# A change to a kernel

A Trainium2 kernel in Tile. Each change is traced through the code before it is run; then its result is given, and at the end why.

## The inputs

From the reference program:

~~~python
D_MODEL = 2048
BATCH = 1
SEQ = 256
DEPTH = 2
CHUNK = 64
Q_BLOCK = 128
EPS = 1e-6
CONV_WIDTH = 4
ML_HEADS = 4
ML_DV = D_MODEL // ML_HEADS
ML_DK = ML_DV // 2
ML_WIDTH = ML_HEADS * ML_DV
SSM_HEAD_DIM = 64
SSM_WIDTH = D_MODEL
SSM_HEADS = SSM_WIDTH // SSM_HEAD_DIM
SSM_GROUPS = 4
SSM_STATE = 128
SSM_CONV_CH = SSM_WIDTH + 2 * SSM_GROUPS * SSM_STATE
ATT_HEADS = D_MODEL // 128
ATT_HEAD_DIM = 128
ATT_WIDTH = ATT_HEADS * ATT_HEAD_DIM
KV_RANK = 512
IDX_HEADS = 16
IDX_DIM = 64
TOPK_MAX = 256
REL_BUCKETS = 32
REL_MAX_DIST = 128
GDN_QK_HEADS = D_MODEL // 128
GDN_V_HEADS = 2 * GDN_QK_HEADS
GDN_HEAD_DIM = 128
GDN_QK_WIDTH = GDN_QK_HEADS * GDN_HEAD_DIM
GDN_V_WIDTH = GDN_V_HEADS * GDN_HEAD_DIM
GDN_CONV_CH = 2 * GDN_QK_WIDTH + GDN_V_WIDTH
SPLIT_AB = (ML_HEADS * ML_DK, ML_HEADS * ML_DK, ML_WIDTH, ML_WIDTH, ML_WIDTH, ML_HEADS, ML_HEADS,
            SSM_WIDTH, SSM_CONV_CH, SSM_HEADS)
IN_AB = sum(SPLIT_AB)
OUT_AB = ML_WIDTH + SSM_WIDTH
~~~

The reference program's inputs, by name, type and shape:

~~~text
x: float32 [1, 256, 2048]
rel_bias: float32 [32, 16]
ab_norm: float32 [1, 2048]
ab_w_in: float32 [1, 2048, 13352]
ab_ml_b_i: float32 [1, 4]
ab_ml_b_f: float32 [1, 4]
ab_ml_norm: float32 [1, 2048]
ab_ssm_conv_w: float32 [1, 4, 3072]
ab_ssm_conv_b: float32 [1, 3072]
ab_ssm_dt_bias: float32 [1, 32]
ab_ssm_a_log: float32 [1, 32]
ab_ssm_d: float32 [1, 32]
ab_ssm_norm: float32 [1, 2048]
ab_w_out: float32 [1, 4096, 2048]
cd_norm: float32 [1, 2048]
cd_w_in: float32 [1, 2048, 18064]
cd_kv_norm: float32 [1, 512]
cd_w_uk: float32 [1, 512, 16, 128]
cd_w_uv: float32 [1, 512, 16, 128]
cd_gdn_conv_w: float32 [1, 4, 8192]
cd_gdn_dt_bias: float32 [1, 32]
cd_gdn_a_log: float32 [1, 32]
cd_gdn_norm: float32 [1, 128]
cd_w_out: float32 [1, 6144, 2048]
final_norm: float32 [2048]
~~~

## The kernel

This version passes the check below. Parts that the changes do not touch are left out, as marked.

~~~python
from contextlib import ExitStack
import concourse.bass as bass
import concourse.tile as tile
from concourse import mybir
from concourse.masks import make_identity
from concourse._compat import with_exitstack
F32 = mybir.dt.float32
F32R = mybir.dt.float32r
I32 = mybir.dt.int32
AF = mybir.ActivationFunctionType
OP = mybir.AluOpType
PSUM = bass.MemoryType.PSUM
DRAM = bass.MemoryType.DRAM
T = 256
D = 2048
EPS = 1e-6
AQ, AK, AV, AO, AZ, AI, AFG, AZB, AXBC, ADT = 0, 1024, 2048, 4096, 6144, 8192, 8196, 8200, 10248, 13320
# ... lines 18 to 22 left out
KG, WR, WS = 4, 3, 2
PAD, SHIFT = 64, {"h": (8, 24), "c": (32, 48), "u": (0, 0)}
# ... lines 25 to 31 left out
def rel_segments():
    def bucket(r):
        n = abs(r)
        b = n if n < REL_EXACT else REL_EXACT - 1 + sum(n >= f for f in LARGE_FROM)
        return b + (REL_HALF if r > 0 else 0)
    segs = []
    for i in range(383):
# ... lines 39 to 41 left out
        else:
            segs.append([i, i + 1, b])
    return segs
@with_exitstack
def trunk(ctx, tc, x, rel_bias, ab_norm, ab_w_in, ab_ml_b_i, ab_ml_b_f, ab_ml_norm, ab_ssm_conv_w,
# ... lines 47 to 50 left out
    V, A, G = nc.vector, nc.scalar, nc.gpsimd
    ticking = []
    class PE:
        @staticmethod
        def matmul(*args, **kw):
            return held(nc.tensor.matmul(*args, **kw))
        @staticmethod
        def transpose(*args, **kw):
            return held(nc.tensor.transpose(*args, **kw))
    def held(ins):
        return tc.keep_in_program_order(ins) if ticking else ins
    x, out = x[0], out[0]
    ab_w_in, ab_w_out, cd_w_in, cd_w_out = ab_w_in[0], ab_w_out[0], cd_w_in[0], cd_w_out[0]
    w_uk = cd_w_uk[0].rearrange("r h d -> r (h d)")
    w_uv = cd_w_uv[0].rearrange("r h d -> r (h d)")
    cp = ctx.enter_context(tc.tile_pool(name="cp", bufs=1))
    wp = ctx.enter_context(tc.tile_pool(name="wp", bufs=3))
    ps = ctx.enter_context(tc.tile_pool(name="ps", bufs=4, space=PSUM))
# ... lines 69 to 77 stand in the diff
    V.memset(tri, 1.0)
    G.affine_select(tri[:, 0:128], tri[:, 0:128], pattern=[[1, 128]], compare_op=OP.is_ge, fill=0.0, base=0, channel_multiplier=-1)
    ones = tri[:, 128:256]
    def mx(name):
        return ps.tile([128, 512], F32, name=name, tag="mx")
    def transpose(dst, src):
        PE.transpose(dst, src, ident[:src.shape[0], :src.shape[0]])
    def columns(name, vecs, pool=None, queue=nc.sync):
        n = sum(r for _, r in vecs)
        col = (pool or cp).tile([128, n], F32, name=name)
        done = 0
        while done < n:
            m = min(128, n - done)
            raw = wp.tile([128, 512], F32, name=name + "_raw", tag="cy", bufs=2)[:, 0:128]
            at = 0
            for v, r in vecs:
                lo, hi = max(at, done), min(at + r, done + m)
                if lo < hi:
                    queue.dma_start(raw[lo - done:hi - done], v[lo - at:hi - at])
                at += r
            pt = mx(name + "_ps")
            transpose(pt[:, :m], raw[:m])
            V.tensor_copy(col[:, done:done + m], pt[:, :m])
            done += m
# ... lines 102 to 110 stand in the diff
        q = wp.tile([128, 32], F32, name="nrq", tag="nrq", bufs=1)[:p, :n]
        V.tensor_scalar(v, src, scalar1=scale, scalar2=EPS, op0=OP.mult, op1=OP.add)
        V.tensor_scalar(q.bitcast(I32), v.bitcast(I32), scalar1=1, scalar2=None, op0=OP.logical_shift_right)
        V.tensor_scalar(dst.bitcast(I32), q.bitcast(I32), scalar1=-1, scalar2=0x5F3759DF, op0=OP.mult, op1=OP.add)
        for _ in range(3):
# ... lines 116 to 121 stand in the diff
            if next(gen, "end") == "end":
                bg.remove(gen)
    def drain(gen):
        for _ in gen:
            pass
        bg.remove(gen)
    steps = []
    scaling = {"gen": iter(()), "done": 8, "wait": None}
    def scaled_to(n):
        while scaling["done"] < n:
            next(scaling["gen"], None)
            scaling["done"] += 1
    def tick():
        if scaling["wait"] is not None and scaling["done"] < 8:
            scaling["wait"] -= 1
            if scaling["wait"] <= 0:
                scaled_to(scaling["done"] + 1)
                scaling["wait"] = 2
        ticking.append(True)
        if steps and next(steps[0], "end") == "end":
            steps.pop(0)
        ticking.clear()
    def lag(n):
        for _ in range(n):
            yield
    def flush():
        while steps:
# ... lines 149 to 181 stand in the diff
            w = load_w(src, r0 + g * 128, KG, [(c0, n, 0)], n, shift)
            if g + KG == nk:
                order = [(k, t) for t in range(2) for k in range(KG)]
# ... lines 185 to 195 stand in the diff
        pts = [ps.tile([128, 512], F32, name=f"pf{b}", tag="pt") for b in range((nb + 1) // 2)]
# ... lines 197 to 204 stand in the diff
                xt, i = X[g + k]
                if xt is hT and not raw:
                    scaled_to(i // 2 + 1)
                bs = slice(b * 128, b * 128 + 128)
                pt = pts[b // 2][:, b % 2 * 256:b % 2 * 256 + 256]
                PE.matmul(pt, wh[:, k, bs], xt[:, i, 0:256], start=g + k == 0 and b % 2 == 0, stop=False)
                PE.matmul(pt, wh[:, k, bs], xt[:, i, 256:512], start=False, stop=False)
                PE.matmul(pt, wl[:, k, bs], xt[:, i, 0:256], start=False, stop=last and k == m - 1 and (b % 2 == 1 or b == nb - 1))
                if at % nb == nb - 1:
                    tick()
        return pts
    def to_unit(pt, unit, k0, nk, gains):
        src = pt[:, :nk * 256].rearrange("p (k t) -> p k t", k=nk)
        if gains is None or len(gains) == 1:
            hi, lo = unit[:, k0:k0 + nk, 0:256], unit[:, k0:k0 + nk, 256:512]
            if gains is None:
                A.copy(hi, src)
                V.tensor_tensor(lo, src, hi.bitcast(F32), op=OP.subtract)
            else:
                A.activation(hi, src, AF.Copy, scale=gains[0])
                V.scalar_tensor_tensor(lo, src, gains[0], hi.bitcast(F32), op0=OP.mult, op1=OP.subtract)
        else:
            for i in range(nk):
                hi, lo = unit[:, k0 + i, 0:256], unit[:, k0 + i, 256:512]
                A.activation(hi, src[:, i], AF.Copy, scale=gains[i])
                V.scalar_tensor_tensor(lo, src[:, i], gains[i], hi.bitcast(F32), op0=OP.mult, op1=OP.subtract)
    def turning(y, unit, k0, nk, gains):
        for i in range(0, nk, 2):
            pt = mx("turn")
            for j in range(2):
                for t in range(2):
                    transpose(pt[:, j * 256 + t * 128:j * 256 + t * 128 + 128], y[:, t, (i + j) * 128:(i + j) * 128 + 128])
            g = gains if gains is None or len(gains) == 1 else gains[i:i + 2]
            to_unit(pt, unit, k0 + i, 2, g)
            yield
# ... lines 240 to 246 stand in the diff
        dg = pool.tile([128, 2, 128], F32, name="dg", tag="dg")
        rb = pool.tile([128, 256], F32, name="rb", tag="rb")
        xg = [pool.tile([128, 8, 256], F32, name=f"xg{i}", tag=tag) for i, tag in enumerate(("Dt", "KD"))]
        def split(i):
            both, part = slice(i * 2, i * 2 + 2), xg[i // 4][:, i % 4 * 2:i % 4 * 2 + 2]
            A.copy(hT[:, both, 0:256], part)
            V.tensor_tensor(hT[:, both, 256:512], part, hT[:, both, 0:256].bitcast(F32), op=OP.subtract)
        def turned(i):
            pt = mx("xt")
            for j in range(2):
                k = i * 2 + j
                for t in range(2):
                    transpose(pt[:, j * 256 + t * 128:j * 256 + t * 128 + 128], xr[:, t, k * 128:k * 128 + 128])
                src, dst, g = pt[:, j * 256:j * 256 + 256], xg[k // 8][:, k % 8], gain[:, k:k + 1]
                if j == 0:
                    A.activation(dst, src, AF.Copy, scale=g)
                else:
                    V.tensor_scalar(dst, src, scalar1=g, scalar2=None, op0=OP.mult)
            split(i)
        def squares(c):
            xc = xr[:, :, c * 512:c * 512 + 512]
            junk = wp.tile([128, 512], F32, name="junk", tag="cy", bufs=2)
            A.activation(junk, xc[:, 0], AF.Square, accum_out=ss[:, 0, c:c + 1])
            junk2 = wp.tile([128, 512], F32, name="junk2", tag="cy", bufs=2)
            V.scalar_tensor_tensor(junk2, xc[:, 1], 1.0, xc[:, 1], op0=OP.mult, op1=OP.mult, accum_out=ss[:, 1, c:c + 1])
        def root():
            V.tensor_reduce(s1, ss, axis=mybir.AxisListType.X, op=OP.add)
            rsqrt(rs, s1, 1.0 / D)
            for t in range(2):
                V.tensor_scalar(dg[:, t], ident, scalar1=rs[:, t:t + 1], scalar2=None, op0=OP.mult)
        def factor():
            yield from lag(at)
            rbp = mx("rbp")
            for t in range(2):
                PE.matmul(rbp[:, t * 128:t * 128 + 128], ones, dg[:, t], start=True, stop=True)
            A.copy(rb, rbp[:, 0:256])
        def rescaled():
            for i in range(8):
                both = xg[i // 4][:, i % 4 * 2:i % 4 * 2 + 2]
                V.tensor_tensor(both, both, rb.unsqueeze(1).to_broadcast([128, 2, 256]), op=OP.mult)
# ... lines 287 to 321 stand in the diff
        q = pool.tile([128, n], F32, name="l1q", tag=tag + "q")[:p]
        A.activation(e, z, AF.Abs)
        A.activation(e, e, AF.Exp, scale=-1.0)
        V.tensor_scalar(q, e, scalar1=2.0, scalar2=None, op0=OP.add)
        V.reciprocal(q, q)
        V.tensor_tensor(e, e, q, op=OP.mult)
        V.tensor_tensor(q, e, e, op=OP.mult)
        V.tensor_scalar(dst, q, scalar1=1.0 / 17, scalar2=None, op0=OP.mult)
        for c in (15, 13, 11, 9, 7, 5, 3):
# ... lines 331 to 370 stand in the diff
        V.tensor_scalar(gcol[:, G_ML:G_ML + 16], gcol[:, G_ML:G_ML + 16], scalar1=0.25, scalar2=None, op0=OP.mult)
        V.tensor_scalar(gcol[:, G_SSM:G_SSM + 16], gcol[:, G_SSM:G_SSM + 16], scalar1=0.5, scalar2=None, op0=OP.mult)
        V.tensor_scalar(gcol[:, G_GDN:G_GDN + 1], gcol[:, G_GDN:G_GDN + 1], scalar1=0.5, scalar2=None, op0=OP.mult)
        xconv = taps[0]
        bi = mp.tile([4, 1], F32, name="bi")
        nc.sync.dma_start(bi, ab_ml_b_i.rearrange("a n -> n a"))
        gbias, nea = [mp.tile([128, 36], F32, name=n) for n in ("gbias", "neab")]
# ... lines 378 to 384 stand in the diff
        RT = mp.tile([128, 2, 128], F32, name="RT")
        R2T = mp.tile([128, 2, 128], F32, name="R2T")
        enm = mp.tile([128, 2, 4], F32, name="enm")
# ... lines 388 to 396 stand in the diff
        bytok = lambda r: r.rearrange("p (t c) -> p t c", t=2)
        V.tensor_scalar(R[0:4], R[0:4], scalar1=bi, scalar2=None, op0=OP.add)
        za, lg = [gt.tile([128, 72], F32, name=n) for n in ("za", "lg")]
        V.tensor_tensor(bytok(za), bytok(pt[:, 0:128])[:, :, 28:64], gbias.unsqueeze(1).to_broadcast([128, 2, 36]), op=OP.add)
        V.tensor_scalar(bytok(za)[:, :, 0:4], bytok(za)[:, :, 0:4], scalar1=-1.0, scalar2=None, op0=OP.mult)
        log1p_exp_neg_abs(lg, za, gt, "ab")
        V.tensor_scalar(za, za, scalar1=0.0, scalar2=0.5, op0=OP.max, op1=OP.mult)
        V.tensor_tensor(za, za, lg, op=OP.add)
        V.tensor_scalar(RT[:, :, 32:64], bytok(za)[:, :, 4:36], scalar1=2.0, scalar2=None, op0=OP.mult)
        V.tensor_tensor(RT[:, :, 64:100], bytok(za), nea.unsqueeze(1).to_broadcast([128, 2, 36]), op=OP.mult)
        cums = mx("cums")
        for r0, c0, n in ((0, 64, 4), (32, 68, 32)):
            PE.matmul(cums[r0:r0 + n, 0:256], RT[:, 0, c0:c0 + n], tri, start=True, stop=False)
            PE.matmul(cums[r0:r0 + n, 128:256], RT[:, 1, c0:c0 + n], tri[:, 0:128], start=False, stop=True)
        R2 = gt.tile([128, 256], F32, name="R2")
        V.memset(R2, 0.0)
        V.tensor_tensor(R2[0:4], R[0:4], cums[0:4, 0:256], op=OP.subtract)
# ... lines 414 to 425 left out
        V.tensor_tensor(brow, cums[0:4, 0:256], crow, op=OP.add)
# ... lines 427 to 431 left out
        pt = mx("R2Tp")
        for t in range(2):
            transpose(pt[:, t * 128:t * 128 + 128], R2[:, t * 128:t * 128 + 128])
        V.tensor_copy(R2T, pt[:, 0:256].rearrange("p (t c) -> p t c", t=2))
        V.tensor_scalar(enm, R2T[:, :, 64:68], scalar1=-1.0, scalar2=88.0, op0=OP.mult, op1=OP.min)
# ... lines 437 to 446 stand in the diff
            def decays(g):
                cbm = sp.tile([128, 2, 128], F32, name="cbm", tag="cbm")
                cbo = sp.tile([128, 128], F32, name="cbo", tag="cbo", bufs=2)
                f = sp.tile([128, 2, 8], F32, name="f", tag="f", bufs=2)
                pt = mx("cbp")
                PE.matmul(pt[:, 0:256], BC[:, g, 0:128], BC[:, 4 + g], start=True, stop=True)
                PE.matmul(pt[:, 256:384], BC[:, g, 128:256], BC[:, 4 + g, 128:256], start=True, stop=True)
# ... lines 454 to 459 left out
                A.activation(cbo, pt[:, 128:256], AF.Copy, scale=0.25)
                heads8 = slice(32 + g * 8, 40 + g * 8)
                V.tensor_tensor(f[:, 0], Ab[:, :, 127], R2T[:, 0, heads8], op=OP.subtract)
                V.tensor_tensor(f[:, 1], R2T[:, 1, heads8], Ab[:, :, 127], op=OP.subtract)
                V.tensor_scalar(f, f, scalar1=0.0, scalar2=None, op0=OP.min)
                A.activation(f, f, AF.Exp)
                V.tensor_tensor(f[:, 0], f[:, 0], RT[:, 0, heads8], op=OP.mult)
                for h in range(8):
                    for c in range(2):
                        ab = Ab[:, h, c * 128:c * 128 + 128]
                        V.tensor_scalar(ab, ab, scalar1=R2T[:, c, 32 + g * 8 + h:33 + g * 8 + h], scalar2=0.0, op0=OP.subtract, op1=OP.min)
                    if h % 4 == 3:
                        A.activation(Ab[:, h - 3:h + 1], Ab[:, h - 3:h + 1], AF.Exp)
# ... lines 473 to 479 left out
            def heads(g, xf, zb, gated):
                xs = sp.tile([128, 2, 512], F32, name="xs", tag="xs")
# ... lines 482 to 516 left out
                ss = sp.tile([128, 2], F32, name="sss", tag="sss")
                rs = sp.tile([128, 2], F32, name="srs", tag="srs")
# ... lines 519 to 524 left out
                if g % 2 == 0:
                    units_b.append(yp.tile([128, 8, 512], F32R, name=f"ub{g // 2}", tag="u"))
# ... lines 527 to 530 left out
            for g in range(4):
# ... lines 532 to 534 left out
                for b in range(2):
                    xf.append(sp.tile([128, 512], F32, name="xf", tag="xf", bufs=2))
# ... lines 537 to 548 left out
        with tc.tile_pool(name="lp", bufs=1) as lp:
            ended = []
            def memory(h, qk, now):
                E = lp.tile([128, 384], F32, name="E", tag="E")
# ... lines 553 to 556 left out
                kq = mx("kq")
# ... lines 558 to 581 left out
                ss = lp.tile([128, 2], F32, name="lss", tag="lss", bufs=2)
                for t in range(2):
# ... lines 584 to 589 left out
                    junk = lp.tile([128, 512], F32, name="ljunk", tag="ljunk")
# ... lines 591 to 593 left out
                rs = lp.tile([128, 2], F32, name="lrs", tag="lrs", bufs=2)
# ... lines 595 to 607 left out
                if h % 2 == 0:
                    units_a.append(yp.tile([128, 8, 512], F32R, name=f"ua{h // 2}", tag="u"))
# ... lines 610 to 613 left out
            rb = mp.tile([32, 16], F32, name="rb")
# ... lines 615 to 625 left out
            for h in range(4):
                pts = proj_feat(ab_w_in, 0, X, [(AQ + h * 256, 256, 0), (AK + h * 256, 256, 256)])
                qk = lp.tile([128, 4, 256], F32, name="qk", tag="qk", bufs=2)
                for b in range(2):
                    A.copy(qk[:, b * 2:b * 2 + 2].rearrange("p b t -> p (b t)"), pts[b])
                now = {}
                steps.append(memory(h, qk, now))
                pts = proj_tok(ab_w_in, 0, X, AV + h * 512)
                v = lp.tile([128, 2, 512], F32, name="v", tag="v", bufs=2)
                A.copy(v[:, 0], pts[0])
                V.tensor_copy(v[:, 1], pts[1])
                now["v"] = v
                pts = proj_tok(ab_w_in, 0, X, AO + h * 512)
# ... lines 639 to 641 left out
                for t in range(2):
                    A.activation(og[:, t], pts[t], AF.Tanh, scale=0.5)
                now["o"] = og
                pts = proj_tok(ab_w_in, 0, X, AZ + h * 512)
# ... lines 646 to 656 left out
            gconv = columns("gconv", [(rows(cd_gdn_conv_w[0, i]), 64) for i in range(4)])
# ... lines 658 to 660 left out
    if stop == "ab":
        nc.sync.dma_start(out.rearrange("(t p) d -> p t d", p=128), xr)
        return
    with ExitStack() as st:
# ... lines 665 to 671 stand in the diff
        Dd = dp.tile([128, 32, 256], F32, name="Dd")
        KDd = dp.tile([32, 2, 128, 128], F32, name="KDd")
        Wd = dp.tile([128, 64, 64], F32, name="Wd")
# ... lines 675 to 679 left out
        iqT = kq.tile([128, 8, 256], F32, name="iqT")
        for i in range(2):
            pts = proj_feat(cd_w_in, 0, X, [(CIQ + i * 512, 512, 0)], raw=i == 0)
            for b in range(2):
                dst = iqT[:, i * 4 + b * 2:i * 4 + b * 2 + 2]
                if i == 0:
                    V.tensor_tensor(dst, pair(pts[b]), rb.unsqueeze(1).to_broadcast([128, 2, 256]), op=OP.mult)
                else:
                    A.copy(dst, pair(pts[b]))
            flush()
        dtb, nea = [kq.tile([128, 32], F32, name=n) for n in ("dtb", "nea")]
        for dst, src in ((dtb, cd_gdn_dt_bias), (nea, cd_gdn_a_log)):
            nc.sync.dma_start(dst, bass.AP(tensor=src.tensor, offset=src.offset, ap=[[0, 128], [1, 32]]))
        A.activation(nea, nea, AF.Exp)
        V.tensor_scalar(nea, nea, scalar1=-2.0, scalar2=None, op0=OP.mult)
        pts = proj_feat(cd_w_in, 0, X, [(CB, 64, 0), (CIW, 16, 64), (CIK, 64, 128), (CIK, 64, 192)])
        ikT = kq.tile([128, 2, 256], F32, name="ikT")
        G.memset(ikT, 0.0)
# ... lines 698 to 703 left out
        sc = kq.tile([128, 384], F32, name="sc")
# ... lines 705 to 760 left out
        def top():
# ... lines 762 to 765 left out
            for c0, n in ((0, 128), (128, 256)):
                cs = slice(c0, c0 + n)
                for i in range(8):
                    src = sc if i == 0 else work
# ... lines 770 to 782 left out
        def pairs(i, kc):
# ... lines 784 to 793 left out
            k0 = kq.tile([128, 4, 128], F32, name="k0", tag="k0", bufs=2)
            KD = kq.tile([128, 8, 256], F32, name="KD", tag="KD")
            junk = kq.tile([128, 128], F32, name="kjunk", tag="kjunk")
            for j in range(4):
# ... lines 798 to 804 left out
                for c in range(2):
                    cs = slice(c * 128, c * 128 + 128)
# ... lines 807 to 824 left out
        pts = proj_tok(cd_w_in, 0, X, CKV)
# ... lines 826 to 831 left out
        V.tensor_scalar(nrk, rk, scalar1=-1.0, scalar2=None, op0=OP.mult)
# ... lines 833 to 835 left out
        pt = mx("rkp")
# ... lines 837 to 843 left out
        at = ExitStack()
        tp = at.enter_context(tc.tile_pool(name="tp", bufs=1))
        sv = ExitStack()
        sp = sv.enter_context(tc.tile_pool(name="sv", bufs=1))
# ... lines 848 to 931 left out
        def new_unit():
            units.append(yp.tile([128, 8, 512], F32R, name=f"uc{len(units)}", tag="u"))
        def out_unit(u, then=None, cols=range(4)):
            out_proj(cd_w_out, u * 1024, units[u], then, cols)
        attended = []
        for g in range(4):
# ... lines 938 to 953 left out
            def attend(g, qd, kd, vd, zc):
# ... lines 955 to 979 left out
                def turned(h):
                    pp = mx("pp")
                    for b in range(3):
                        transpose(pp[:, b * 128:b * 128 + 128], L[h][:, b * 128:b * 128 + 128])
                    L[h] = ap.tile([128, 384], F32, name="PT", tag="PT", bufs=2)
                    A.copy(L[h], pp[:, 0:384])
                def values(h):
                    hs, b, at = slice(h * 128, h * 128 + 128), h // 2, h % 2 * 256
# ... lines 988 to 1011 left out
        with tc.tile_pool(name="gp", bufs=1) as gp:
# ... lines 1013 to 1025 left out
            for i in range(4):
# ... lines 1027 to 1047 left out
                for s in range(2):
# ... lines 1049 to 1051 left out
                    k0 = gp.tile([128, 2, 128], F32, name="k0g", tag="k0g", bufs=2)
# ... lines 1053 to 1062 left out
                    def scores(s, h0, kT, QD, Wt):
                        pq = mx("pq")
                        for j in range(2):
                            for c in range(2):
                                cs = slice(c * 128, c * 128 + 128)
# ... lines 1068 to 1087 left out
                    for b in range(2):
                        vf.append(gp.tile([128, 512], F32, name="vf", tag="vf", bufs=2))
# ... lines 1090 to 1092 left out
                    def delta(s, h0, qc, kT, k0, QD, Wt, vf, o, z, rq, rq2):
# ... lines 1094 to 1107 left out
                        for c in range(2):
                            cs = slice(c * 128, c * 128 + 128)
# ... lines 1110 to 1133 left out
                            if c == 0:
# ... lines 1135 to 1138 left out
                                pS = mx("pS")
                                for j in range(2):
                                    js = slice(j * 256, j * 256 + 256)
                                    PE.matmul(pS[:, js], k0[:, j], u[:, js], start=True, stop=True)
# ... lines 1143 to 1145 left out
                            else:
                                V.tensor_tensor(o[:, 1], po, o[:, 1], op=OP.add)
                        sso = gp.tile([128, 8], F32, name="sso", tag="sso", bufs=2)
                        for c in range(2):
                            for h in range(4):
                                A.activation(v[:, c, hsl[h]], o[:, c, hsl[h]], AF.Square, accum_out=sso[:, c * 4 + h:c * 4 + h + 1])
                        dup = lambda r: r.rearrange("p (c j) -> p c j", c=2)[:, :, s * 2:s * 2 + 2].unsqueeze(3).to_broadcast([128, 2, 2, 2])
# ... lines 1153 to 1155 left out
                        rsqrt(ys, sso, 1.0 / 128)
# ... lines 1157 to 1163 left out
                        yield from turning(o, units[-1], s * 4, 4, [gcol[:, G_GDN:G_GDN + 1]])
                    flush()
                    steps.append(delta(s, h0, qc, kT, k0, QD, Wt, vf, o, z, rq, rq2))
                    if i <= 2:
                        out_unit(i + 1, cols=(0, 1) if s == 0 else (2, 3))
            flush()
# ... lines 1170 to 1205 stand in the diff
        'cd_gdn_a_log', 'cd_gdn_norm', 'cd_w_out', 'final_norm']
_OUTS = [((1, 256, 2048), 'float32')]
def kernel(**inputs):
    import numpy as _np
# ... lines 1210 to 1215 left out
    for name in _INS:
        a = _np.ascontiguousarray(inputs[name])
        arrays[f"in_{name}_dram"] = a
        args.append(nc.dram_tensor(f"in_{name}_dram", a.shape, _mybir.dt.from_np(a.dtype), kind="ExternalInput").ap())
    for i, (shape, dtype) in enumerate(_OUTS):
        dt = _mybir.dt.from_np(_np.dtype(dtype))
        args.append(nc.dram_tensor(f"out_{i}_dram", shape, dt, kind="ExternalOutput").ap())
# ... lines 1223 to 1227 left out
~~~

## The check

Each version is built for the chip and then run in the instruction-level simulator with its race detector on. The run must end, and the outputs must be finite and agree with the reference within bounds. A version can fail by a data race, a semaphore race, a deadlock, NaN or inf, wrong values, a read of memory that it has not written, or a refusal by the build. The simulator fills memory that was never written with NaN and refuses most reads of bytes that still belong to an earlier tile. Tile gives a tile its slot at its first write; tiles of one tag take their slots in the order in which the code first writes them, while other ready work may be reordered; a deadlock over slots is found when the kernel is built. The race detector takes semaphore waits and drains, with what follows from them, as order. Queue order serves between TensorE's matmuls and transposes, except in the row-tile case below; on another engine it does not order a compute instruction's write after an earlier compute instruction's read, whatever the distance. It also counts as data races, when nothing orders them, two engines on one PSUM bank and 32-partition quadrant, reads included; two matmuls from different row tiles of one tiling mode into one bank and quadrant; and two Pool instructions in which different Q7 cores both read or both write the same 16 partitions, the cores being counted from each operand's start partition. A wait on an engine's compute instruction covers its earlier compute instructions. Most reads of SBUF or PSUM bytes last written under another tensor's name are refused, padding included.

## Change 1, to the kernel above

~~~diff
--- before.py
+++ after.py
@@ -69,9 +69,12 @@
     dp = ctx.enter_context(tc.tile_pool(name="dp", bufs=1, space=DRAM))
     xr = cp.tile([128, 2, D], F32, name="xr")
     gab_raw = cp.tile([16, 128], F32, name="gab_raw")
+    X_PARTS = [[(0, 1024), (1024, 2048)], [(0, 1024), (1024, 1536), (1536, 2048)]]
+    for t in range(2):
+        for a, b in X_PARTS[t]:
+            nc.sync.dma_start(xr[:, t, a:b], x[t * 128:t * 128 + 128, a:b])
     nc.scalar.dma_start(gab_raw, ab_norm[0].rearrange("(b p) -> b p", p=128))
-    for c in range(4):
-        (nc.scalar if c else nc.sync).dma_start(xr[:, :, c * 512:c * 512 + 512], x[:, c * 512:c * 512 + 512].rearrange("(t p) d -> p t d", p=128))
+    pin = tc.keep_in_program_order
     ident = cp.tile([128, 128], F32, name="ident")
     make_identity(nc, ident)
     tri = cp.tile([128, 256], F32, name="tri")
@@ -102,9 +105,6 @@
         return col
     rows = lambda ap: ap.rearrange("(b p) -> b p", p=128)
     gab = cp.tile([128, 16], F32, name="gab")
-    gab_ps = mx("gab_ps")
-    transpose(gab_ps[:, 0:16], gab_raw)
-    V.tensor_copy(gab, gab_ps[:, 0:16])
     def rsqrt(dst, src, scale):
         p, n = src.shape
         v = wp.tile([128, 32], F32, name="nrv", tag="nrv", bufs=1)[:p, :n]
@@ -116,6 +116,29 @@
             V.tensor_tensor(q, dst, dst, op=OP.mult)
             V.scalar_tensor_tensor(q, q, -0.5, v, op0=OP.mult, op1=OP.mult)
             V.scalar_tensor_tensor(dst, q, 1.5, dst, op0=OP.add, op1=OP.mult)
+    quarters = cp.tile([128, 3], F32, name="quarters")
+    for i in range(3):
+        V.memset(quarters[:, i:i + 1], 0.25 ** i / D)
+    def row_roots(pool, pin=lambda ins: ins):
+        s1 = pool.tile([128, 2], F32, name="rrs", tag="rrs")
+        v0 = pool.tile([128, 2, 3], F32, name="rrv0", tag="rrv0")
+        v = pool.tile([128, 2, 3], F32, name="rrv", tag="rrv")
+        q = pool.tile([128, 2], F32, name="rrq", tag="rrq")
+        y = pool.tile([128, 2], F32, name="rry", tag="rry")
+        def before_last(t, sums):
+            pin(V.tensor_reduce(s1[:, t:t + 1], sums, axis=mybir.AxisListType.X, op=OP.add))
+            pin(V.tensor_scalar(s1[:, t:t + 1], s1[:, t:t + 1], scalar1=EPS * D, scalar2=None, op0=OP.add))
+            pin(V.tensor_scalar(v0[:, t], quarters, scalar1=s1[:, t:t + 1], scalar2=None, op0=OP.mult))
+        def root(t, last):
+            yt, qt = y[:, t:t + 1], q[:, t:t + 1]
+            pin(V.scalar_tensor_tensor(v[:, t], quarters, last, v0[:, t], op0=OP.mult, op1=OP.add))
+            pin(V.tensor_scalar(qt.bitcast(I32), v[:, t, 0:1].bitcast(I32), scalar1=1, scalar2=None, op0=OP.logical_shift_right))
+            pin(V.tensor_scalar(yt.bitcast(I32), qt.bitcast(I32), scalar1=-1, scalar2=0x5F3759DF, op0=OP.mult, op1=OP.add))
+            for i in range(3):
+                pin(V.tensor_scalar(qt, yt, scalar1=yt, scalar2=v[:, t, i:i + 1], op0=OP.mult, op1=OP.mult))
+                pin(V.scalar_tensor_tensor(yt, qt, -3.0, yt, op0=OP.add, op1=OP.mult))
+            return yt
+        return before_last, root
     bg = []
     def pump():
         for gen in list(bg):
@@ -149,33 +172,40 @@
             tick()
     def load_w(src, r0, nk, pieces, n, shift):
         pump()
-        shaped = lambda w: w.rearrange("p (k n) -> p k n", n=n)
-        wr = shaped(wp.tile([128, KG * 512], F32, name="wr", tag="wr", bufs=WR))
-        if sum(m for _, m, _ in pieces) < n:
-            G.memset(wr[:, 0:nk, 0:n], 0.0)
-        for c0, m, at in pieces:
-            nc.sync.dma_start(wr[:, 0:nk, at:at + m], src[r0:r0 + nk * 128, c0:c0 + m].rearrange("(k p) n -> p k n", p=128))
-        wh = shaped(wp.tile([128, KG * 512 + PAD], F32R, name="wh", tag="wh", bufs=WS)[:, shift:shift + KG * 512])
-        wl = shaped(wp.tile([128, KG * 512 + PAD], F32R, name="wl", tag="wl", bufs=WS)[:, shift:shift + KG * 512])
+        wr = raw_w(src, r0, nk, pieces, n)
+        wh, wl = parts_w(n, shift)
         with tc.high_priority():
             A.copy(wh[:, 0:nk, 0:n], wr[:, 0:nk, 0:n])
             V.tensor_tensor(wl[:, 0:nk, 0:n], wr[:, 0:nk, 0:n], wh[:, 0:nk, 0:n].bitcast(F32), op=OP.subtract)
         return wh, wl
-    def proj_tok(src, r0, X, c0, n=512, apart=False):
-        pts = [ps.tile([128, 512], F32, name=f"pt{t}", tag="pt") for t in range(2)]
+    def raw_w(src, r0, nk, pieces, n, parts=None):
+        wr = wp.tile([128, KG * 512], F32, name="wr", tag="wr", bufs=WR).rearrange("p (k n) -> p k n", n=n)
+        if sum(m for _, m, _ in pieces) < n:
+            G.memset(wr[:, 0:nk, 0:n], 0.0)
+        k = 0
+        for m in parts or [nk]:
+            for c0, nc_, at in pieces:
+                nc.sync.dma_start(wr[:, k:k + m, at:at + nc_], src[r0 + k * 128:r0 + (k + m) * 128, c0:c0 + nc_].rearrange("(k p) n -> p k n", p=128))
+            k += m
+        return wr
+    def parts_w(n, shift):
+        return [wp.tile([128, KG * 512 + PAD], F32R, name=name, tag=name, bufs=WS)[:, shift:shift + KG * 512].rearrange("p (k n) -> p k n", n=n)
+                for name in ("wh", "wl")]
+    def proj_tok(src, r0, X, c0, n=512, apart=()):
+        pts = [ps.tile([128, 512], F32, name=f"pt{i}", tag="pt") for i in range(len(apart) or 2)]
         nk = len(X)
         shift = SHIFT[X[0][0].name[0]][0]
-        def part(w, k, t):
+        def part(pt, w, k, t, cs):
             (wh, wl), (xt, i) = w, X[k]
             hi, lo = xt[:, i, t * 128:t * 128 + 128], xt[:, i, 256 + t * 128:384 + t * 128]
-            PE.matmul(pts[t][:, :n], hi, wh[:, k % KG, :n], start=k == 0, stop=False)
-            PE.matmul(pts[t][:, :n], hi, wl[:, k % KG, :n], start=False, stop=False)
-            PE.matmul(pts[t][:, :n], lo, wh[:, k % KG, :n], start=False, stop=k == nk - 1)
+            PE.matmul(pt[:, cs], hi, wh[:, k % KG, cs], start=k == 0, stop=False)
+            PE.matmul(pt[:, cs], hi, wl[:, k % KG, cs], start=False, stop=False)
+            PE.matmul(pt[:, cs], lo, wh[:, k % KG, cs], start=False, stop=k == nk - 1)
         if apart:
             w = [load_w(src, r0 + g * 128, KG, [(c0, n, 0)], n, shift) for g in range(0, nk, KG)]
-            for t in range(2):
+            for pt, (t, cs) in zip(pts, apart):
                 for k in range(nk):
-                    part(w[k // KG], k, t)
+                    part(pt, w[k // KG], k, t, cs)
                     tick()
             return pts
         for g in range(0, nk, KG):
@@ -185,11 +215,11 @@
             else:
                 order = [(k, t) for k in range(KG) for t in range(2)]
             for i, (k, t) in enumerate(order):
-                part(w, g + k, t)
+                part(pts[t], w, g + k, t, slice(0, n))
                 if i % 2:
                     tick()
         return pts
-    def proj_feat(src, r0, X, pieces, groups=None, raw=False):
+    def proj_feat(src, r0, X, pieces, loads=None, raw=False):
         n = max(p[2] + p[1] for p in pieces)
         n = (n + 127) // 128 * 128
         nb = n // 128
@@ -197,8 +227,8 @@
         nk = len(X)
         shift = SHIFT[X[0][0].name[0]][1]
         kg = KG * 512 // n
-        for g, m in groups or [(g, min(kg, nk - g)) for g in range(0, nk, kg)]:
-            wh, wl = load_w(src, r0 + g * 128, m, pieces, n, shift)
+        for g, m in [(g, min(kg, nk - g)) for g in range(0, nk, kg)]:
+            wh, wl = loads[g // kg] if loads else load_w(src, r0 + g * 128, m, pieces, n, shift)
             last = g + m == nk
             order = [(k, b) for b in range(nb) for k in range(m)] if last else [(k, b) for k in range(m) for b in range(nb)]
             for at, (k, b) in enumerate(order):
@@ -240,7 +270,7 @@
     def turn(*args):
         for _ in turning(*args):
             pass
-    def normed(gain, pool, first, at):
+    def normed(gain, pool, at):
         ss = pool.tile([128, 2, 4], F32, name="ss", tag="ss")
         s1 = pool.tile([128, 2], F32, name="s1", tag="s1")
         rs = pool.tile([128, 2], F32, name="rs", tag="rs")
@@ -287,35 +317,106 @@
                 split(i)
                 yield
         with tc.high_priority():
-            if first:
-                for i in range(8):
-                    turned(i)
-            else:
-                for c in range(4):
-                    squares(c)
-                    if c:
-                        turned(c * 2 - 2)
-                        turned(c * 2 - 1)
-                root()
-                turned(6)
-                turned(7)
-        if first:
             for c in range(4):
                 squares(c)
+                if c:
+                    turned(c * 2 - 2)
+                    turned(c * 2 - 1)
             root()
+            turned(6)
+            turned(7)
         steps.append(factor())
         scaling.update(gen=rescaled(), done=0, wait=None)
         return [(hT, k) for k in range(16)], rb
+    def first_normed(pool, loads, cols, n, shift):
+        ss = pool.tile([128, 2, 4], F32, name="ss", tag="ss")
+        xs = pool.tile([128, 2, D], F32, name="xs0", tag="xs0")
+        before_last, root = row_roots(pool, pin)
+        raw = [raw_w(ab_w_in, 0, 4, cols, n, (1, 1, 2)), raw_w(ab_w_in, 512, 4, cols, n, (2, 2)), raw_w(ab_w_in, 1024, 4, cols, n)]
+        def square(E, t, a, b, i):
+            junk = wp.tile([128, 512], F32, name="junk", tag="cy", bufs=2)[:, 0:b - a]
+            src, to = xr[:, t, a:b], ss[:, t, i:i + 1]
+            if E is A:
+                pin(A.activation(junk, src, AF.Square, accum_out=to))
+            else:
+                pin(V.scalar_tensor_tensor(junk, src, 1.0, src, op0=OP.mult, op1=OP.mult, accum_out=to))
+        def scaled(i, ts=(0, 1)):
+            cs = slice(i * 256, i * 256 + 256)
+            if 0 in ts:
+                pin(A.activation(xs[:, 0, cs], xr[:, 0, cs], AF.Copy, scale=y[0]))
+            if 1 in ts:
+                pin(V.tensor_scalar(xs[:, 1, cs], xr[:, 1, cs], scalar1=y[1], scalar2=None, op0=OP.mult))
+        pts = {}
+        def turned(i):
+            pt = pts[i] = mx("xt")
+            for j in range(2):
+                for t in range(2):
+                    k = i * 2 + j
+                    transpose(pt[:, j * 256 + t * 128:j * 256 + t * 128 + 128], xs[:, t, k * 128:k * 128 + 128])
+        def split(i):
+            for j in range(2):
+                k = i * 2 + j
+                src, hi, lo, g = pts[i][:, j * 256:j * 256 + 256], hT[:, k, 0:256], hT[:, k, 256:512], gab[:, k:k + 1]
+                pin(A.activation(hi, src, AF.Copy, scale=g))
+                pin(V.scalar_tensor_tensor(lo, src, g, hi.bitcast(F32), op0=OP.mult, op1=OP.subtract))
+        def part(g, k0, k1, E=(A, V)):
+            if len(loads) == g:
+                loads.append(parts_w(n, shift))
+            wh, wl = loads[g]
+            ks = slice(k0, k1)
+            if A in E:
+                pin(A.copy(wh[:, ks], raw[g][:, ks]))
+            if V in E:
+                pin(V.tensor_tensor(wl[:, ks], raw[g][:, ks], wh[:, ks].bitcast(F32), op=OP.subtract))
+        y = []
+        for c in range(4):
+            square(V if c % 2 else A, 0, c * 512, c * 512 + 512, c)
+            if c == 2:
+                before_last(0, ss[:, 0, 0:3])
+        y.append(root(0, ss[:, 0, 3:4]))
+        gab_ps = mx("gab_ps")
+        transpose(gab_ps[:, 0:16], gab_raw)
+        for c in range(3):
+            square(A, 1, c * 512, c * 512 + 512, c)
+        pin(V.tensor_scalar(gab, gab_ps[:, 0:16], scalar1=-0.125, scalar2=None, op0=OP.mult))
+        scaled(0, (0,))
+        before_last(1, ss[:, 1, 0:3])
+        square(V, 1, 1536, 2048, 3)
+        part(0, 0, 1, (A,))
+        y.append(root(1, ss[:, 1, 3:4]))
+        scaled(0, (1,))
+        turned(0)
+        scaled(1, (0,))
+        part(0, 0, 1, (V,))
+        scaled(1, (1,))
+        split(0)
+        turned(1)
+        part(0, 1, 2)
+        yield
+        scaled(2)
+        split(1)
+        for i in range(1, 8):
+            if i == 2:
+                raw.append(raw_w(ab_w_in, 1536, 4, cols, n))
+            part(i // 2, i % 2 * 2, i % 2 * 2 + 2)
+            if i < 7:
+                turned(i + 1)
+                if i < 6:
+                    scaled(i + 2)
+                split(i + 1)
+            yield
+            yield
     pair = lambda pt: pt.rearrange("p (k t) -> p k t", k=2)
     def out_proj(w, r0, unit, then=None, cols=range(4)):
         X = [(unit, k) for k in range(8)]
         for c in cols:
-            pts = proj_tok(w, r0, X, c * 512, apart=then is not None and c == 3)
-            for t in range(2):
-                xc = xr[:, t, c * 512:c * 512 + 512]
-                V.tensor_tensor(xc, pts[t], xc, op=OP.add)
+            apart = then[1] if then and c == 3 else ()
+            pts = proj_tok(w, r0, X, c * 512, apart=apart)
+            for pt, (t, cs) in zip(pts, apart or ((0, slice(0, 512)), (1, slice(0, 512)))):
+                xc = xr[:, t, c * 512 + cs.start:c * 512 + cs.stop]
+                V.tensor_tensor(xc, pt[:, cs], xc, op=OP.add)
                 if then:
-                    then(c, t)
+                    then[0](c, t, cs)
     def log1p_exp_neg_abs(dst, z, pool, tag):
         p, n = z.shape
         e = pool.tile([128, n], F32, name="l1e", tag=tag + "e")[:p]
@@ -331,40 +432,45 @@
             V.scalar_tensor_tensor(dst, dst, 1.0 / c, q, op0=OP.add, op1=OP.mult)
         V.scalar_tensor_tensor(dst, dst, 1.0, e, op0=OP.add, op1=OP.mult)
     def conv_gate(pt, taps, b, nb, bias, dst):
-        y = wp.tile([128, 512], F32, name="cy", tag="cy", bufs=2)
-        for i in range(2):
-            u, yi = pt[:, i * 256:i * 256 + 256], y[:, i * 256:i * 256 + 256]
-            tap = lambda k: taps[:, k * nb + b + i:k * nb + b + i + 1]
-            if bias is None:
-                A.activation(yi, u, AF.Copy, scale=tap(3))
-            else:
-                A.activation(yi, u, AF.Identity, scale=tap(3), bias=bias[:, b + i:b + i + 1])
-            for s in (1, 2, 3):
-                V.scalar_tensor_tensor(yi[:, s:256], u[:, 0:256 - s], tap(3 - s), yi[:, s:256], op0=OP.mult, op1=OP.add)
-        A.activation(dst, y, AF.Tanh, scale=0.5)
-        V.scalar_tensor_tensor(dst, dst, 1.0, y, op0=OP.add, op1=OP.mult)
+        with tc.high_priority():
+            y = wp.tile([128, 512], F32, name="cy", tag="cy", bufs=2)
+            for i in range(2):
+                u, yi = pt[:, i * 256:i * 256 + 256], y[:, i * 256:i * 256 + 256]
+                tap = lambda k: taps[:, k * nb + b + i:k * nb + b + i + 1]
+                if bias is None:
+                    A.activation(yi, u, AF.Copy, scale=tap(3))
+                else:
+                    A.activation(yi, u, AF.Identity, scale=tap(3), bias=bias[:, b + i:b + i + 1])
+                for s in (1, 2, 3):
+                    V.scalar_tensor_tensor(yi[:, s:256], u[:, 0:256 - s], tap(3 - s), yi[:, s:256], op0=OP.mult, op1=OP.add)
+            A.activation(dst, y, AF.Tanh, scale=0.5)
+            V.scalar_tensor_tensor(dst, dst, 1.0, y, op0=OP.add, op1=OP.mult)
     def gate2(dst, pt):
-        A.activation(dst, pt, AF.Tanh, scale=0.5)
-        V.scalar_tensor_tensor(dst, dst, 1.0, pt, op0=OP.add, op1=OP.mult)
+        with tc.high_priority():
+            A.activation(dst, pt, AF.Tanh, scale=0.5)
+            V.scalar_tensor_tensor(dst, dst, 1.0, pt, op0=OP.add, op1=OP.mult)
     yp = ctx.enter_context(tc.tile_pool(name="yp", bufs=2))
     hT = cp.tile([128, 16, 512], F32R, name="hT")
     with ExitStack() as st:
         mp = st.enter_context(tc.tile_pool(name="mp", bufs=1))
         np1 = ExitStack()
-        X, rb = normed(gab, np1.enter_context(tc.tile_pool(name="np1", bufs=1)), True, 9)
-        rb2 = rb.unsqueeze(1).to_broadcast([128, 2, 256])
+        X = [(hT, k) for k in range(16)]
+        first_w = []
+        beginning = first_normed(np1.enter_context(tc.tile_pool(name="np1", bufs=1)), first_w, [(AXBC + 2048, 512, 0)], 512, SHIFT["h"][1])
+        next(beginning)
+        steps.append(beginning)
         BC = mp.tile([128, 8, 256], F32, name="BC")
         taps = []
         def bc_half(i):
-            pts = proj_feat(ab_w_in, 0, X, [(AXBC + 2048 + i * 512, 512, 0)], None if i else [(0, 1), (1, 1), (2, 2), (4, 4), (8, 4), (12, 4)], raw=True)
+            pts = proj_feat(ab_w_in, 0, X, [(AXBC + 2048 + i * 512, 512, 0)], None if i else first_w)
             if not taps:
                 taps.append(columns("xconv", [(rows(ab_ssm_conv_w[0, k]), 24) for k in range(4)] + [(rows(ab_ssm_conv_b[0]), 24)], mp))
             xconv = taps[0]
             for b in range(2):
-                V.tensor_tensor(pair(pts[b]), pair(pts[b]), rb2, op=OP.mult)
                 conv_gate(pts[b], xconv, 16 + i * 4 + b * 2, 24, xconv[:, 96:120], BC[:, i * 4 + b * 2:i * 4 + b * 2 + 2].rearrange("p b t -> p (b t)"))
         bc_half(0)
         flush()
+        np1.close()
         gcol = columns("gcol", [(rows(ab_ml_norm[0]), 16), (rows(ab_ssm_norm[0]), 16),
                                 (rows(cd_norm[0]), 16), (rows(cd_kv_norm[0]), 4), (rows(cd_gdn_norm[0]), 1)])
         G_ML, G_SSM, G_CD, G_KV, G_GDN = 0, 16, 32, 48, 52
@@ -378,7 +484,7 @@
         V.memset(nea, -2.0)
         for dst, src, at, n in ((gbias, ab_ml_b_f, 0, 4), (gbias, ab_ssm_dt_bias, 4, 32), (nea, ab_ssm_a_log, 4, 32)):
             nc.sync.dma_start(dst[:, at:at + n], bass.AP(tensor=src.tensor, offset=src.offset, ap=[[0, 128], [1, n]]))
-        A.activation(nea[:, 4:36], nea[:, 4:36], AF.Exp)
+        pin(A.activation(nea[:, 4:36], nea[:, 4:36], AF.Exp))
         V.tensor_scalar(nea[:, 4:36], nea[:, 4:36], scalar1=-2.0, scalar2=None, op0=OP.mult)
         dskip = mp.tile([128, 32], F32, name="dskip")
         nc.sync.dma_start(dskip, bass.AP(tensor=ab_ssm_d.tensor, offset=ab_ssm_d.offset, ap=[[0, 128], [1, 32]]))
@@ -388,9 +494,9 @@
         cb = mp.tile([128, 4, 256], F32, name="cb")
         tmps = ExitStack()
         gt = tmps.enter_context(tc.tile_pool(name="gt", bufs=1))
-        pts = proj_feat(ab_w_in, 0, X, [(AI, 4, 0), (AFG, 4, 28), (ADT, 32, 32)], raw=True)
+        pts = proj_feat(ab_w_in, 0, X, [(AI, 4, 0), (AFG, 4, 28), (ADT, 32, 32)])
         R = gt.tile([64, 256], F32, name="R")
-        V.tensor_tensor(R, pts[0][0:64, 0:256], rb[0:64], op=OP.mult)
+        A.copy(R, pts[0][0:64, 0:256])
         pt = mx("RTp")
         for t in range(2):
             transpose(pt[:, t * 64:t * 64 + 64], R[:, t * 128:t * 128 + 128])
@@ -437,10 +543,7 @@
         A.activation(enm, enm, AF.Exp)
         nc.sync.dma_start(cb, bass.AP(tensor=cd_.tensor, offset=cd_.offset, ap=[[0, 128], [256, 4], [1, 256]]))
         tmps.close()
-        scaling["wait"] = 4
         bc_half(1)
-        scaled_to(8)
-        np1.close()
         with tc.tile_pool(name="sp", bufs=1) as sp:
             units_b = []
             Ms = {}
@@ -665,7 +768,7 @@
         qp = st.enter_context(tc.tile_pool(name="qp", bufs=1))
         kp = ExitStack()
         kq = kp.enter_context(tc.tile_pool(name="kq", bufs=1))
-        X, rb = normed(gcol[:, G_CD:G_CD + 16], kq, False, 6)
+        X, rb = normed(gcol[:, G_CD:G_CD + 16], kq, 6)
         scaling["wait"] = 9
         kTd = dp.tile([16, 128, 256], F32, name="kTd")
         k0d = dp.tile([128, 16, 128], F32, name="k0d")
@@ -1170,36 +1273,50 @@
         with tc.tile_pool(name="fp", bufs=1) as fp:
             gb = fp.tile([128, D], F32, name="gb", tag="gb")
             nc.sync.dma_start(gb, bass.AP(tensor=final_norm.tensor, offset=final_norm.offset, ap=[[0, 128], [1, D]]))
-            ss = fp.tile([128, 2, 4], F32, name="fss")
-            s1 = fp.tile([128, 2], F32, name="fs1")
-            rs = fp.tile([128, 2], F32, name="frs")
-            def scaled(t, d, E):
-                cs = slice(d * 512, d * 512 + 512)
-                if E is A:
-                    A.activation(xr[:, t, cs], xr[:, t, cs], AF.Copy, scale=rs[:, t:t + 1])
-                else:
-                    V.tensor_scalar(xr[:, t, cs], xr[:, t, cs], scalar1=rs[:, t:t + 1], scalar2=None, op0=OP.mult)
-                nc.sync.dma_start(out[t * 128:t * 128 + 128, cs], xr[:, t, cs])
-            def gained(c, t):
-                xc = xr[:, t, c * 512:c * 512 + 512]
-                jk = fp.tile([128, 512], F32, name="fjunk", tag="fjunk", bufs=2)
-                squared = A.activation(jk, xc, AF.Square, accum_out=ss[:, t, c:c + 1])
-                (V if t and c < 3 else G).tensor_tensor(xc, xc, gb[:, c * 512:c * 512 + 512], op=OP.mult)
-                if c < 3:
+            A.activation(gb, gb, AF.Copy, scale=-0.125)
+            ss = fp.tile([128, 2, 5], F32, name="fss")
+            before_last, root = row_roots(fp)
+            def gained(c, t, cs):
+                at = slice(c * 512 + cs.start, c * 512 + cs.stop)
+                xc, n = xr[:, t, at], cs.stop - cs.start
+                jk = fp.tile([128, 512], F32, name="fjunk", tag="fjunk", bufs=2)[:, 0:n]
+                i = c + (cs.start > 0)
+                if c < 3 or cs.stop < 512:
+                    A.activation(jk, xc, AF.Square, accum_out=ss[:, t, i:i + 1])
+                    (V if t and c < 3 else G).tensor_tensor(xc, xc, gb[:, at], op=OP.mult)
+                    if i == 2 + t:
+                        before_last(t, ss[:, t, 0:i + 1])
                     return
                 if t:
-                    with tc.issue_after(squared.ins):
-                        for d in range(1, 4):
-                            scaled(0, d, A)
-                V.tensor_reduce(s1[:, t:t + 1], ss[:, t], axis=mybir.AxisListType.X, op=OP.add)
-                rsqrt(rs[:, t:t + 1], s1[:, t:t + 1], 1.0 / D)
+                    V.scalar_tensor_tensor(jk, xc, 1.0, xc, op0=OP.mult, op1=OP.mult, accum_out=ss[:, t, i:i + 1])
+                else:
+                    A.activation(jk, xc, AF.Square, accum_out=ss[:, t, i:i + 1])
+                    G.tensor_tensor(xc, xc, gb[:, at], op=OP.mult)
+                yt = root(t, ss[:, t, i:i + 1])
+                rows = slice(t * 128, t * 128 + 128)
+                def by_v(a, b):
+                    V.tensor_scalar(xr[:, t, a:b], xr[:, t, a:b], scalar1=yt, scalar2=None, op0=OP.mult)
+                def by_a(a, b):
+                    A.activation(xr[:, t, a:b], xr[:, t, a:b], AF.Copy, scale=yt)
+                def store(queue, a, b):
+                    queue.dma_start(out[rows, a:b], xr[:, t, a:b])
                 if t:
-                    for d in range(4):
-                        scaled(1, d, A if d % 2 else V)
+                    by_v(0, 512)
+                    store(nc.sync, 0, 512)
+                    by_a(512, 1024)
+                    store(nc.scalar, 512, 1024)
+                    by_v(1024, 1536)
+                    by_a(1536, at.start)
+                    store(nc.sync, 1024, 1536)
+                    V.scalar_tensor_tensor(xc, xc, yt, gb[:, at], op0=OP.mult, op1=OP.mult)
+                    store(nc.sync, 1536, 2048)
                 else:
-                    scaled(0, 0, A)
+                    for d in range(0, 2048, 1024):
+                        by_a(d, d + 512)
+                        by_a(d + 512, d + 1024)
+                        store(nc.sync, d, d + 1024)
             out_unit(4)
-            out_unit(5, gained)
+            out_unit(5, (gained, ((0, slice(0, 512)), (1, slice(0, 256)), (1, slice(256, 512)))))
 _INS = ['x', 'rel_bias', 'ab_norm', 'ab_w_in', 'ab_ml_b_i', 'ab_ml_b_f', 'ab_ml_norm', 'ab_ssm_conv_w',
         'ab_ssm_conv_b', 'ab_ssm_dt_bias', 'ab_ssm_a_log', 'ab_ssm_d', 'ab_ssm_norm', 'ab_w_out',
         'cd_norm', 'cd_w_in', 'cd_kv_norm', 'cd_w_uk', 'cd_w_uv', 'cd_gdn_conv_w', 'cd_gdn_dt_bias',
~~~

### Trace

1. The hunks in order.
   - Loads: `xr` arrives in five sync DMAs, and `pin = tc.keep_in_program_order`.
   - `gab`: its transpose moves into `first_normed`.
   - `row_roots` and `quarters`: new [128,2] and [128,2,3] fp32 tiles.
   - `load_w` is split into `raw_w` (tag `wr`, 3 slots) and `parts_w` (tags `wh`, `wl`, 2 slots each).
   - `proj_tok`: `apart` becomes a list of (t, columns).
   - `proj_feat`: `groups` becomes `loads`, a list of prepared (wh, wl).
   - `normed` loses `first`; `first_normed` is a new generator using `ss`, `xs0`, `hT`, tag `mx` and tag `cy`.
   - `out_proj`, `conv_gate`, `gate2`: arguments or priority.
   - The BC half takes `first_w`, `np1` closes earlier, and the gates projection drops `rb`.
   - Tail: `gained` works on split columns, with stores on two queues.

2. Does the Newton chain of `root` give the right scale? `quarters[i]` is 0.25^i/D, so `v[:, t, i]` is 0.25^i(mean+EPS).
   - With y0 the guess, `(q - 3) * y` gives -2·y1.
   - Squaring gives 4·y1², and the factor 0.25 cancels the 4, so the next value is 4·y2.
   - The third trip, with 1/16, gives -8·y3.
   - `gab` is scaled by -0.125 and `gb` by -0.125, so the product is +1.
   - The first sum for row 0 covers `ss[:, 0, 0:3]` (c = 0..2) and `last` is column 3. The tail's row 1 has i = 0..3 in `before_last` and i = 4 as `last`, which is why `fss` has five columns. Row 0 uses i = 0..2, then 3.
   The values agree.

3. Are the new operands legal? `tensor_scalar(qt, yt, scalar1=yt, scalar2=v[...])` has two fp32 pointer scalars; the Trainium skill (VectorE page, scalar operands) requires that two share a dtype, and they do. `scalar_tensor_tensor(lo, src, g, hi...)` takes one PSUM tensor and one SBUF tensor. `G.tensor_tensor` touches only `xr` and `gb`, both SBUF. Nothing is refused here.

4. Do the tail's five sums and its PSUM tiles fit? `proj_tok` makes `len(apart)` = 3 tiles of tag `pt` for c = 3, within `bufs=4`. `zip(pts, apart)` gives (t=0, 0:512), (t=1, 0:256), (t=1, 256:512). `out_proj` reads `pt[:, cs]`, the same columns that `part` writes. Consistent.

5. Can the `wr` slots deadlock? `raw[0..2]` fill three slots. `raw[3]` is requested at i = 2, after `part(0, 2, 4)` at i = 1, the last reader of `raw[0]`. With `loads` given, no `load_w` runs in between. For `wh`, the third pair (i = 4) needs the first pair's matmuls, k = 0..3, and the fourth pair (i = 6) needs k = 4..7; both are traced by then. No cycle appears, provided the ticks fall as counted next.

6. Is every weight part written before the matmul that reads it? `proj_feat` with n = 512 has nb = 4, kg = 4 and nk = 16, so groups start at g = 0, 4, 8, 12. The tick line is `if at % nb == nb - 1: tick()`. In groups 0 to 2 the order is k outer and b inner, so one tick follows each k. Before any tick, the code up to the first `yield` has written hT units 0 to 3's first pair (`split(0)`: k = 0, 1) and parts `part(0, 0, 1)` and `part(0, 1, 2)`, that is weights k = 0, 1.

7. The first line of step 6 about hT is corrected: `split(0)` writes hT k = 0 and 1 only; `split(1)` comes after the first `yield`. Ticks by hand, each body followed by two yields:
   - tick 1 (after k=0): `split(1)` writes hT 2, 3; i=1 runs `part(0, 2, 4)` and `split(2)` for hT 4, 5.
   - tick 2: only the second yield.
   - tick 3 (after k=2): i=2, `part(1, 0, 2)`, hT 6, 7.
   - tick 5 (after k=4): i=3, `part(1, 2, 4)`, hT 8, 9.
   - tick 7: i=4, `part(2, 0, 2)`, hT 10, 11.
   - tick 9: i=5, `part(2, 2, 4)`, hT 12, 13.
   - tick 11 (after k=10): i=6, `part(3, 0, 2)`, hT 14, 15.
   - tick 12 (after k=11): second yield.
   - tick 13: i=7, `part(3, 2, 4)`.
   For k = 2, 4, 6, 8 and 10 the writes precede the reads in program order, and `loads[1]`, `loads[2]`, `loads[3]` exist when g = 4, 8, 12 index them.

8. Does the last group keep that margin? At g = 12, `last` is true, so `order = [(k, b) for b in range(nb) for k in range(m)]`: b outer.
   - at=0: k=0, b=0 reads `wh[:, 0]`; written at tick 11.
   - at=1: k=1; written at tick 11.
   - at=2: k=2, b=0 reads `wh[:, 2]` and then `wl[:, 2]`.
   - at=3: k=3 reads `wh[:, 3]`; only after it is `at % 4 == 3`, giving tick 13.
   So the writes of parts 2 and 3 come after the first reads of them in program order.

9. Could another tick have run earlier? `tick` does one `next(steps[0])`. Before `bc_half(0)` only `next(beginning)` runs the generator, to the first yield. `load_w` is not called in this projection, and `pump` serves `bg`, not `steps`. `scaled_to` returns at once, since `scaling["done"]` is 8. The count of twelve ticks before g = 12 stands.

10. What do the bytes hold at that read? `loads[3]` is the fourth tile of tags `wh` and `wl` with `WS` = 2, so it takes the slot of `loads[1]`. `part(3, 0, 2)` wrote only k = 0, 1 of it; k = 2, 3 still carry group 1's weights, under the earlier tile. Tile orders conflicting accesses by program order, so the matmul depends on no later write, and `part(3, 2, 4)` waits behind the read. The read hits an earlier tile's bytes, which the simulator refuses.

11. Remaining places: the `cy` junk tiles are used in pinned order with two slots; `np1.close()` comes after `flush()`, when the generator is exhausted; `R` is now a plain copy of `pts[0][0:64, 0:256]` because X is already fully normalised. None of these fails earlier than the matmul of k = 14.

12. Forecast: the fault of steps 8 to 10 does not depend on the schedule, since the program order itself places the read before the write, and it occurs in the first projection. A stale-tile read is expected to stop the run before any value comparison.

Verdict before the run: it reads memory that it has not written, or goes out of bounds (chance of passing: 5 in 100).

### Result

The version read memory that it had not written, or went out of bounds.

~~~text
RuntimeError: Attempt to read data for sbuf tensor wh_392 (id: 39) accessed memory that's potentially conflicting with
  - wh_240 (line 192, id: 35)
~~~

## Trying a fix

Steps 8 to 10 found this fault. `wh_392` fits `loads[3]` and `wh_240`, created at line 192, likely is `loads[1]`, whose slot it took. The repair must run `part(3, 2, 4)` by tick 12; dropping the `yield` before i = 7 keeps `proj_feat`'s order.

~~~diff
--- before.py
+++ after.py
@@ -406,5 +406,6 @@
                 split(i + 1)
             yield
-            yield
+            if i != 6:
+                yield
     pair = lambda pt: pt.rearrange("p (k t) -> p k t", k=2)
     def out_proj(w, r0, unit, then=None, cols=range(4)):
~~~

The body for i = 6 still runs at tick 11, and that for i = 7 now runs at tick 12, after k = 11 and before any matmul of the last group. The slot of `loads[1]` was last read at k = 7, and `raw[3]` was requested at tick 3, so no slot cycle appears. Earlier ticks are unmoved. A second fault could still hide in the pinned orders, the raised priorities or the rewritten tail, none of which has run yet. Chance of passing: 82 in 100.

The patched version passed the check.

The pass confirms that moving `part(3, 2, 4)` to tick 12 cures the fault; the patched version was not run on a chip. It gives up one tick of spacing. "must run `part(3, 2, 4)` by tick 12" is too strong: a k-outer last group in `order` could keep tick 13. "none of which has run yet" is false: pinned instructions in `first_normed` had run before the refused read.

## Why change 1 failed

A read traced before its write gets no dependency on it, and the check refuses most reads of bytes that still belong to an earlier tile, a matmul's weights here.

Before the change, `load_w` wrote every slice that a group reads before any matmul of that group, so the b-outer last group was safe.

By the code a chip would be harmed: the b = 0 matmuls of local k = 2 and 3 would multiply group 1's weights (not run).

The trace in hindsight. Steps 7 and 8 decided it, by the tick count against the last group's order; step 10 foresaw the kind of refusal.

Step 1 is false in "`row_roots` and `quarters`: new [128,2] and [128,2,3] fp32 tiles": `quarters` is [128, 3]. Step 6 is false in "hT units 0 to 3's first pair": `split(0)` writes hT 0 and 1, as step 7 corrects.

Recounted, the ticks, the slot order and the scale chain of step 2 hold. The patched version settles in the check the doubts closed in steps 2 to 5 and 11. No second fault showed.

To carry over. When tile writes move into a generator advanced by ticks inside the consuming loop, list for every group, the last with its own loop order included, which tick writes each slice and which matmul first reads it.
